# ReLU followed by a sum over the last axis

A Trainium2 kernel in raw Bass, and a series of changes to it. Each change is traced through the code, then its result is given.

The 16384 rows of `x` become 128 columns of `res` over 128 partitions: seven chunks of 16 columns go through three slots of `buf`, and a tail of 16 columns goes into slot 1 and, in part, into `seam`. For the first six chunks ScalarE applies ReLU in place and VectorE sums rows with `tensor_reduce`; a few rows there, and all later rows but the last two, are done whole by either engine with an accumulator output. The last rows are cut into pieces whose partial sums lie beside raw values in `seam`, so that one more pass over `seam` gives each row's total. SP issues every load and store; `s_in` orders loads before compute, `s_act` orders ScalarE before VectorE, `s_dve` frees a slot for its next load, and `s_half`, `s_seam` and `s_last` order the end. Column 0 is turned by a VectorE transpose so that its store is contiguous.

## The reference

~~~python
import numpy as np
def setup_inputs():
    batch, seq, dim = 32, 512, 1024
    return {
        "x": np.random.randn(batch, seq, dim).astype(np.float32),
    }
def reference(x: np.ndarray) -> np.ndarray:
    relu_x = np.maximum(x, 0)
    return np.sum(relu_x, axis=-1).astype(np.float32)
import numpy as _np_drawn
_drawn = setup_inputs
def setup_inputs():
    _np_drawn.random.seed(29391719)
    return _drawn()
~~~

## The kernel

This version passes the check below.

~~~python
import concourse.bass as bass
from concourse import mybir
P = 128
D = 1024
BIG = 16
NB = 3
REGIONS = [1, 111, 16]
CHUNKS = [[(0, 0, 1), (1, 0, 15)]] + [[(1, 16 * c + 15, 16)] for c in range(6)]
ACT_STEPS = [[16], [7, 9], [7, 9], [7, 9], [4, 5, 7], [3, 4, 5]]
DVE_STEPS = [[4, 4, 4, 4], [7, 3, 3, 3], [7, 3, 3, 3], [7, 4, 5], [4, 5, 7], [3, 4, 5]]
TAIL = [9, 4]
CUT = 784
HEAD = 320
SHARE = 176
def kernel_body(
    nc: bass.Bass,
    x: bass.AP,
    out: bass.AP,
):
    fp32 = mybir.dt.float32
    ALU = mybir.AluOpType
    AF = mybir.ActivationFunctionType
    X = mybir.AxisListType.X
    B, S, _ = x.shape
    J = B * S // P
    NBIG = len(CHUNKS)
    assert BIG * NBIG + sum(TAIL) + 3 == J == sum(REGIONS)
    xr = x.rearrange("b s d -> (b s) d")
    of = out.rearrange("b s -> (b s)")
    start = [sum(REGIONS[:i]) for i in range(len(REGIONS))]
    xv = [
        xr[P * s : P * (s + n), :].rearrange("(p j) d -> p j d", p=P)
        for s, n in zip(start, REGIONS)
    ]
    ov = [of[P * s : P * (s + n)].rearrange("(p j) -> p j", p=P) for s, n in zip(start, REGIONS)]
    buf = nc.alloc_sbuf_tensor("buf", [P, NB, BIG, D], fp32)
    w = D - CUT
    seam = nc.alloc_sbuf_tensor("seam", [P, 1 + w + HEAD + 2], fp32)
    res = nc.alloc_sbuf_tensor("res", [P, J], fp32)
    turned = nc.alloc_sbuf_tensor("turned", [P, 32], fp32)
    n_in = NBIG + len(TAIL) + 2
    s_in = [nc.alloc_semaphore(f"s_in{i}") for i in range(n_in)]
    s_act = nc.alloc_semaphore("s_act")
    s_dve = nc.alloc_semaphore("s_dve")
    s_fact = nc.alloc_semaphore("s_fact")
    s_fdve = nc.alloc_semaphore("s_fdve")
    s_half = nc.alloc_semaphore("s_half")
    s_seam = nc.alloc_semaphore("s_seam")
    s_last = nc.alloc_semaphore("s_last")
    s_turn = nc.alloc_semaphore("s_turn")
    s_store = nc.alloc_semaphore("s_store")
    s_out = nc.alloc_semaphore("s_out")
    sp, act, dve = nc.sync, nc.scalar, nc.vector
    NTWO = len(ACT_STEPS)
    done = [sum(map(len, DVE_STEPS[: c + 1])) for c in range(NTWO)]
    tb = NBIG % NB
    code = nc.main_func.blocks[0].instructions
    arrival = next(
        i
        for i, ins in enumerate(code)
        if ins.engine == mybir.EngineType.SP and type(ins).__name__ == "InstDrain"
    )
    for c in range(NBIG + 1):
        if c >= NB:
            sp.wait_ge(s_dve, done[c - NB])
        if c < NBIG:
            i = 0
            for g, j, n in CHUNKS[c]:
                sp.dma_start(
                    out=buf[:, c % NB, i : i + n, :], in_=xv[g][:, j : j + n, :]
                ).then_inc(s_in[c], 16)
                i += n
                if c == 0:
                    code.insert(arrival, code.pop())
                    arrival += 1
    r = 0
    tail = []
    for i, n in enumerate(TAIL):
        sp.dma_start(out=buf[:, tb, r : r + n, :], in_=xv[-1][:, r : r + n, :]).then_inc(
            s_in[NBIG + i], 16
        )
        tail.append((r, n, s_in[NBIG + i]))
        r += n
    rows = xv[-1].rearrange("p j d -> p (j d)")[:, r * D : (r + 3) * D]
    flat = buf[:, tb, r : r + 3, :].rearrange("p j d -> p (j d)")
    first, second = [(0, D + CUT), (2 * D + HEAD, 3 * D)]
    for k, (lo, hi) in enumerate((first, second)):
        sp.dma_start(out=flat[:, lo:hi], in_=rows[:, lo:hi]).then_inc(
            s_in[NBIG + len(TAIL) + k], 16
        )
    sp.dma_start(out=seam[:, 1 : 1 + w + HEAD], in_=rows[:, D + CUT : 2 * D + HEAD]).then_inc(s_seam, 16)
    sp.wait_ge(s_turn, 1)
    sp.dma_start(
        out=of[0:P].rearrange("(k q) -> k q", q=32), in_=turned[0:P:32, 0:32]
    ).then_inc(s_store, 16)
    sp.wait_ge(s_fact, 1)
    sp.wait_ge(s_fdve, 1)
    sp.wait_ge(s_in[-1], 16)
    sp.dma_start(out=ov[1][:, :], in_=res[:, start[1] : start[2]]).then_inc(s_store, 16)
    def on_act(t, acc):
        return act.activation(t, t, AF.Relu, accum_out=acc)
    def on_dve(t, acc):
        return dve.tensor_scalar(
            out=t, in0=t, scalar1=0.0, scalar2=None, op0=ALU.max, op1=ALU.add, accum_out=acc
        )
    def row(c, i):
        return buf[:, c % NB, i, :], res[:, c * BIG + i : c * BIG + i + 1]
    k = 0
    for c in range(NTWO):
        alone = BIG - sum(ACT_STEPS[c])
        act.wait_ge(s_in[c], 16 * len(CHUNKS[c]))
        r = 0
        ready = []
        for n in ACT_STEPS[c]:
            t = buf[:, c % NB, r : r + n, :]
            act.activation(t, t, AF.Relu).then_inc(s_act, 1)
            k += 1
            ready += [k] * n
            r += n
        for i in range(BIG - alone // 2, BIG):
            on_act(*row(c, i))
        if alone:
            dve.wait_ge(s_in[c], 16 * len(CHUNKS[c]))
            for i in range(BIG - alone, BIG - alone // 2):
                on_dve(*row(c, i))
        r = seen = 0
        for n in DVE_STEPS[c]:
            if ready[r + n - 1] > seen:
                seen = ready[r + n - 1]
                dve.wait_ge(s_act, seen)
            dve.tensor_reduce(
                out=res[:, c * BIG + r : c * BIG + r + n],
                in_=buf[:, c % NB, r : r + n, :],
                axis=X,
                op=ALU.add,
            ).then_inc(s_dve, 1)
            r += n
        if c == 1:
            dve.wait_ge(s_dve, done[c])
            dve.transpose(out=turned[:, :], in_=res[:, 0:32]).then_inc(s_turn, 1)
    j0 = NBIG * BIG
    for c in range(NTWO, NBIG):
        act.wait_ge(s_in[c], 16 * len(CHUNKS[c]))
        dve.wait_ge(s_in[c], 16 * len(CHUNKS[c]))
        for i in range(BIG):
            ins = (on_act if i % 2 else on_dve)(*row(c, i))
            if i >= BIG - 2:
                ins.then_inc(s_fact if i % 2 else s_fdve, 1)
    for r, n, s in tail:
        act.wait_ge(s, 16)
        dve.wait_ge(s, 16)
        for i in range(r, r + n):
            f = on_act if (i - r + n) % 2 else on_dve
            f(buf[:, tb, i, :], res[:, j0 + i : j0 + i + 1])
    lo, hi = first
    act.wait_ge(s_in[-2], 16)
    dve.wait_ge(s_in[-2], 16)
    on_act(flat[:, lo:D], res[:, J - 3 : J - 2])
    on_dve(flat[:, D:hi], seam[:, 0:1]).then_inc(s_half, 1)
    k = 1 + w
    lo, hi = second
    act.wait_ge(s_in[-1], 16)
    dve.wait_ge(s_in[-1], 16)
    on_act(flat[:, lo : lo + SHARE], seam[:, k + HEAD : k + HEAD + 1]).then_inc(s_seam, 1)
    on_dve(flat[:, lo + SHARE : hi], seam[:, k + HEAD + 1 : k + HEAD + 2]).then_inc(s_seam, 1)
    act.wait_ge(s_seam, 16 + 2)
    act.wait_ge(s_half, 1)
    on_act(seam[:, 0:k], res[:, J - 2 : J - 1]).then_inc(s_last, 1)
    dve.wait_ge(s_seam, 16 + 2)
    on_dve(seam[:, k : k + HEAD + 2], res[:, J - 1 : J]).then_inc(s_last, 1)
    sp.wait_ge(s_last, 2)
    sp.dma_start(out=ov[-1][:, :], in_=res[:, start[-1] : J]).then_inc(s_out, 16)
    sp.wait_ge(s_store, 16 * (len(REGIONS) - 1))
    sp.wait_ge(s_out, 16)
_INS = ['x']
_OUTS = [((32, 512), 'float32')]
def kernel(**inputs):
    import numpy as _np
    import concourse.bacc as _bacc
    from concourse import mybir as _mybir
    from concourse.bass_utils import run_bass_kernel_spmd as _run
    nc = _bacc.Bacc("TRN2", target_bir_lowering=False, num_devices=1)
    arrays, args = {}, []
    for name in _INS:
        a = _np.ascontiguousarray(inputs[name])
        if a.dtype.kind in "iu":
            a = a.astype(_np.int64)
        arrays[f"in_{name}_dram"] = a
        args.append(nc.dram_tensor(f"in_{name}_dram", a.shape, _mybir.dt.from_np(a.dtype), kind="ExternalInput").ap())
    for i, (shape, dtype) in enumerate(_OUTS):
        dt = _mybir.dt.from_np(_np.dtype(dtype))
        args.append(nc.dram_tensor(f"out_{i}_dram", shape, dt, kind="ExternalOutput").ap())
    kernel_body(nc, *args)
    r = _run(nc, [arrays], core_ids=[0])
    got = tuple(r.results[0][f"out_{i}_dram"] for i in range(len(_OUTS)))
    return got[0]
~~~

## The check

Each version is built for the chip and then run in the instruction-level simulator with its race detector on. The run must end, and the outputs must be finite and agree with the reference within bounds. A version can fail by a data race (a PSUM bank conflict among them), a semaphore race, a deadlock, NaN or inf, wrong values, a read of memory that it has not written, or a refusal by the build. The simulator fills memory that was never written with NaN and refuses most reads of bytes that still belong to an earlier tile.

## Change 1, to the kernel above

~~~diff
--- before.py
+++ after.py
@@ -7,11 +7,10 @@
 REGIONS = [1, 111, 16]
 CHUNKS = [[(0, 0, 1), (1, 0, 15)]] + [[(1, 16 * c + 15, 16)] for c in range(6)]
 ACT_STEPS = [[16], [7, 9], [7, 9], [7, 9], [4, 5, 7], [3, 4, 5]]
-DVE_STEPS = [[4, 4, 4, 4], [7, 3, 3, 3], [7, 3, 3, 3], [7, 4, 5], [4, 5, 7], [3, 4, 5]]
-TAIL = [9, 4]
-CUT = 784
-HEAD = 320
-SHARE = 176
+DVE_STEPS = [[4, 5, 7], [7, 4, 5], [7, 4, 5], [7, 4, 5], [4, 5, 7], [3, 4, 5]]
+TAIL = [8, 4, 2]
+CUT = 912
+HEAD = 256
 def kernel_body(
     nc: bass.Bass,
     x: bass.AP,
@@ -24,7 +23,7 @@
     B, S, _ = x.shape
     J = B * S // P
     NBIG = len(CHUNKS)
-    assert BIG * NBIG + sum(TAIL) + 3 == J == sum(REGIONS)
+    assert BIG * NBIG + sum(TAIL) + 2 == J == sum(REGIONS)
     xr = x.rearrange("b s d -> (b s) d")
     of = out.rearrange("b s -> (b s)")
     start = [sum(REGIONS[:i]) for i in range(len(REGIONS))]
@@ -35,10 +34,10 @@
     ov = [of[P * s : P * (s + n)].rearrange("(p j) -> p j", p=P) for s, n in zip(start, REGIONS)]
     buf = nc.alloc_sbuf_tensor("buf", [P, NB, BIG, D], fp32)
     w = D - CUT
-    seam = nc.alloc_sbuf_tensor("seam", [P, 1 + w + HEAD + 2], fp32)
+    seam = nc.alloc_sbuf_tensor("seam", [P, 2 + w + HEAD + 2], fp32)
     res = nc.alloc_sbuf_tensor("res", [P, J], fp32)
     turned = nc.alloc_sbuf_tensor("turned", [P, 32], fp32)
-    n_in = NBIG + len(TAIL) + 2
+    n_in = NBIG + len(TAIL) + 3
     s_in = [nc.alloc_semaphore(f"s_in{i}") for i in range(n_in)]
     s_act = nc.alloc_semaphore("s_act")
     s_dve = nc.alloc_semaphore("s_dve")
@@ -81,14 +80,14 @@
         )
         tail.append((r, n, s_in[NBIG + i]))
         r += n
-    rows = xv[-1].rearrange("p j d -> p (j d)")[:, r * D : (r + 3) * D]
-    flat = buf[:, tb, r : r + 3, :].rearrange("p j d -> p (j d)")
-    first, second = [(0, D + CUT), (2 * D + HEAD, 3 * D)]
-    for k, (lo, hi) in enumerate((first, second)):
+    rows = xv[-1].rearrange("p j d -> p (j d)")[:, r * D : (r + 2) * D]
+    flat = buf[:, tb, r : r + 2, :].rearrange("p j d -> p (j d)")
+    first, second, third = [(0, CUT), (D + D // 2, 2 * D), (D + HEAD, D + D // 2)]
+    for k, (lo, hi) in enumerate((first, second, third)):
         sp.dma_start(out=flat[:, lo:hi], in_=rows[:, lo:hi]).then_inc(
             s_in[NBIG + len(TAIL) + k], 16
         )
-    sp.dma_start(out=seam[:, 1 : 1 + w + HEAD], in_=rows[:, D + CUT : 2 * D + HEAD]).then_inc(s_seam, 16)
+    sp.dma_start(out=seam[:, 2 : 2 + w + HEAD], in_=rows[:, CUT : D + HEAD]).then_inc(s_seam, 16)
     sp.wait_ge(s_turn, 1)
     sp.dma_start(
         out=of[0:P].rearrange("(k q) -> k q", q=32), in_=turned[0:P:32, 0:32]
@@ -105,6 +104,8 @@
         )
     def row(c, i):
         return buf[:, c % NB, i, :], res[:, c * BIG + i : c * BIG + i + 1]
+    act.wait_ge(s_in[0], 16)
+    act.drain()
     k = 0
     for c in range(NTWO):
         alone = BIG - sum(ACT_STEPS[c])
@@ -150,21 +151,22 @@
         act.wait_ge(s, 16)
         dve.wait_ge(s, 16)
         for i in range(r, r + n):
-            f = on_act if (i - r + n) % 2 else on_dve
+            f = on_act if (i - r) % 2 else on_dve
             f(buf[:, tb, i, :], res[:, j0 + i : j0 + i + 1])
     lo, hi = first
+    act.wait_ge(s_in[-3], 16)
+    dve.wait_ge(s_in[-3], 16)
+    on_act(flat[:, lo : CUT // 2], seam[:, 0:1]).then_inc(s_half, 1)
+    on_dve(flat[:, CUT // 2 : hi], seam[:, 1:2]).then_inc(s_half, 1)
+    k = 2 + w
+    lo, hi = second
     act.wait_ge(s_in[-2], 16)
-    dve.wait_ge(s_in[-2], 16)
-    on_act(flat[:, lo:D], res[:, J - 3 : J - 2])
-    on_dve(flat[:, D:hi], seam[:, 0:1]).then_inc(s_half, 1)
-    k = 1 + w
-    lo, hi = second
-    act.wait_ge(s_in[-1], 16)
+    on_act(flat[:, lo:hi], seam[:, k + HEAD : k + HEAD + 1]).then_inc(s_seam, 1)
+    lo, hi = third
     dve.wait_ge(s_in[-1], 16)
-    on_act(flat[:, lo : lo + SHARE], seam[:, k + HEAD : k + HEAD + 1]).then_inc(s_seam, 1)
-    on_dve(flat[:, lo + SHARE : hi], seam[:, k + HEAD + 1 : k + HEAD + 2]).then_inc(s_seam, 1)
+    on_dve(flat[:, lo:hi], seam[:, k + HEAD + 1 : k + HEAD + 2]).then_inc(s_seam, 1)
     act.wait_ge(s_seam, 16 + 2)
-    act.wait_ge(s_half, 1)
+    act.wait_ge(s_half, 2)
     on_act(seam[:, 0:k], res[:, J - 2 : J - 1]).then_inc(s_last, 1)
     dve.wait_ge(s_seam, 16 + 2)
     on_dve(seam[:, k : k + HEAD + 2], res[:, J - 1 : J]).then_inc(s_last, 1)
~~~

This change recuts the tail into pieces of 8, 4 and 2 rows with two final rows split around `seam`, regroups `DVE_STEPS`, and makes ScalarE wait for 16 on `s_in[0]` and drain before its loop. Two things are to be checked: whether the partial sums and columns in `seam` cover each final row exactly once, and whether 16 on `s_in[0]` is a well-defined point given every DMA that increments it.

With `CUT = 912` and `HEAD = 256`, `w` is 112, `k` is 114 and `seam` has 372 columns. Row `J - 2` is flat 0–455 (ScalarE, column 0), 456–911 (VectorE, column 1) and 112 raw values in columns 2–113. Row `J - 1` is 256 raw values in columns 114–369, flat 1536–2047 in column 370 and flat 1280–1535 in column 371. Each element is covered once.

`CHUNKS[0]` has two entries, and both DMAs carry `.then_inc(s_in[c], 16)` with c = 0: the one-row load brings the count to 16, the fifteen-row load to 32. No wait separates them. The Trainium skill, page "DMA: Bandwidth & Descriptors", says that with two transfers in flight on one semaphore the later one's increments can fill the earlier one's count.

So `act.wait_ge(s_in[0], 16)` can be met by either DMA: a semaphore race. On a chip this would harm nothing, since the loop's wait for 32 still precedes the first read of `buf`.

Verdict: it fails with a semaphore race.

Result: the version failed with a semaphore race.

~~~text
SemaphoreRace: Activation (I-76) waits for semaphore $100 s_in0 >= 16, which can be met by SP (I-49) (incremented it to 16) and also by SP (I-50) (incremented it to 32): on hardware the wait may pass after either.
~~~

## Change 2, to the kernel above

~~~diff
--- before.py
+++ after.py
@@ -7,11 +7,10 @@
 REGIONS = [1, 111, 16]
 CHUNKS = [[(0, 0, 1), (1, 0, 15)]] + [[(1, 16 * c + 15, 16)] for c in range(6)]
 ACT_STEPS = [[16], [7, 9], [7, 9], [7, 9], [4, 5, 7], [3, 4, 5]]
-DVE_STEPS = [[4, 4, 4, 4], [7, 3, 3, 3], [7, 3, 3, 3], [7, 4, 5], [4, 5, 7], [3, 4, 5]]
-TAIL = [9, 4]
-CUT = 784
-HEAD = 320
-SHARE = 176
+DVE_STEPS = [[4, 5, 7], [7, 4, 5], [7, 4, 5], [7, 4, 5], [4, 5, 7], [3, 4, 5]]
+TAIL = [8, 4, 2]
+CUT = 912
+HEAD = 256
 def kernel_body(
     nc: bass.Bass,
     x: bass.AP,
@@ -24,7 +23,7 @@
     B, S, _ = x.shape
     J = B * S // P
     NBIG = len(CHUNKS)
-    assert BIG * NBIG + sum(TAIL) + 3 == J == sum(REGIONS)
+    assert BIG * NBIG + sum(TAIL) + 2 == J == sum(REGIONS)
     xr = x.rearrange("b s d -> (b s) d")
     of = out.rearrange("b s -> (b s)")
     start = [sum(REGIONS[:i]) for i in range(len(REGIONS))]
@@ -35,10 +34,10 @@
     ov = [of[P * s : P * (s + n)].rearrange("(p j) -> p j", p=P) for s, n in zip(start, REGIONS)]
     buf = nc.alloc_sbuf_tensor("buf", [P, NB, BIG, D], fp32)
     w = D - CUT
-    seam = nc.alloc_sbuf_tensor("seam", [P, 1 + w + HEAD + 2], fp32)
+    seam = nc.alloc_sbuf_tensor("seam", [P, 2 + w + HEAD + 2], fp32)
     res = nc.alloc_sbuf_tensor("res", [P, J], fp32)
     turned = nc.alloc_sbuf_tensor("turned", [P, 32], fp32)
-    n_in = NBIG + len(TAIL) + 2
+    n_in = NBIG + len(TAIL) + 3
     s_in = [nc.alloc_semaphore(f"s_in{i}") for i in range(n_in)]
     s_act = nc.alloc_semaphore("s_act")
     s_dve = nc.alloc_semaphore("s_dve")
@@ -61,6 +60,8 @@
         if ins.engine == mybir.EngineType.SP and type(ins).__name__ == "InstDrain"
     )
     for c in range(NBIG + 1):
+        if c == 1:
+            sp.wait_ge(s_in[0], 16)
         if c >= NB:
             sp.wait_ge(s_dve, done[c - NB])
         if c < NBIG:
@@ -81,14 +82,14 @@
         )
         tail.append((r, n, s_in[NBIG + i]))
         r += n
-    rows = xv[-1].rearrange("p j d -> p (j d)")[:, r * D : (r + 3) * D]
-    flat = buf[:, tb, r : r + 3, :].rearrange("p j d -> p (j d)")
-    first, second = [(0, D + CUT), (2 * D + HEAD, 3 * D)]
-    for k, (lo, hi) in enumerate((first, second)):
+    rows = xv[-1].rearrange("p j d -> p (j d)")[:, r * D : (r + 2) * D]
+    flat = buf[:, tb, r : r + 2, :].rearrange("p j d -> p (j d)")
+    first, second, third = [(0, CUT), (D + D // 2, 2 * D), (D + HEAD, D + D // 2)]
+    for k, (lo, hi) in enumerate((first, second, third)):
         sp.dma_start(out=flat[:, lo:hi], in_=rows[:, lo:hi]).then_inc(
             s_in[NBIG + len(TAIL) + k], 16
         )
-    sp.dma_start(out=seam[:, 1 : 1 + w + HEAD], in_=rows[:, D + CUT : 2 * D + HEAD]).then_inc(s_seam, 16)
+    sp.dma_start(out=seam[:, 2 : 2 + w + HEAD], in_=rows[:, CUT : D + HEAD]).then_inc(s_seam, 16)
     sp.wait_ge(s_turn, 1)
     sp.dma_start(
         out=of[0:P].rearrange("(k q) -> k q", q=32), in_=turned[0:P:32, 0:32]
@@ -150,21 +151,22 @@
         act.wait_ge(s, 16)
         dve.wait_ge(s, 16)
         for i in range(r, r + n):
-            f = on_act if (i - r + n) % 2 else on_dve
+            f = on_act if (i - r) % 2 else on_dve
             f(buf[:, tb, i, :], res[:, j0 + i : j0 + i + 1])
     lo, hi = first
+    act.wait_ge(s_in[-3], 16)
+    dve.wait_ge(s_in[-3], 16)
+    on_act(flat[:, lo : CUT // 2], seam[:, 0:1]).then_inc(s_half, 1)
+    on_dve(flat[:, CUT // 2 : hi], seam[:, 1:2]).then_inc(s_half, 1)
+    k = 2 + w
+    lo, hi = second
     act.wait_ge(s_in[-2], 16)
-    dve.wait_ge(s_in[-2], 16)
-    on_act(flat[:, lo:D], res[:, J - 3 : J - 2])
-    on_dve(flat[:, D:hi], seam[:, 0:1]).then_inc(s_half, 1)
-    k = 1 + w
-    lo, hi = second
-    act.wait_ge(s_in[-1], 16)
+    on_act(flat[:, lo:hi], seam[:, k + HEAD : k + HEAD + 1]).then_inc(s_seam, 1)
+    lo, hi = third
     dve.wait_ge(s_in[-1], 16)
-    on_act(flat[:, lo : lo + SHARE], seam[:, k + HEAD : k + HEAD + 1]).then_inc(s_seam, 1)
-    on_dve(flat[:, lo + SHARE : hi], seam[:, k + HEAD + 1 : k + HEAD + 2]).then_inc(s_seam, 1)
+    on_dve(flat[:, lo:hi], seam[:, k + HEAD + 1 : k + HEAD + 2]).then_inc(s_seam, 1)
     act.wait_ge(s_seam, 16 + 2)
-    act.wait_ge(s_half, 1)
+    act.wait_ge(s_half, 2)
     on_act(seam[:, 0:k], res[:, J - 2 : J - 1]).then_inc(s_last, 1)
     dve.wait_ge(s_seam, 16 + 2)
     on_dve(seam[:, k : k + HEAD + 2], res[:, J - 1 : J]).then_inc(s_last, 1)
~~~

This change recuts the tail and its last two rows, regroups `DVE_STEPS`, and makes SP wait for 16 on `s_in[0]` before it issues the second chunk. Two things are to be checked: whether SP's wait for 16 on `s_in[0]` names a definite state of the DMAs that increment it, and whether the `s_half` and `s_seam` counts order every partial sum before `seam` is read.

`CHUNKS[0]` lists `(0, 0, 1)` and `(1, 0, 15)`, and both loads end in `.then_inc(s_in[c], 16)` with c = 0. SP issues them back to back, so both can be in flight when SP reaches `sp.wait_ge(s_in[0], 16)` in the pass for c = 1. One load accounts for 0 to 16, the other for 16 to 32. Each load's sixteen engines post their own +1, so a count of 16 can hold increments of either load. The wait names no definite state: it is a semaphore race. On a chip it would do no damage, because SP goes on to load chunk 1 into slot 1, which nobody uses yet, and ScalarE still waits for 32.

At the end `s_half` gets one increment from each engine and ScalarE waits for 2 before it reads `seam[:, 0:k]`. `s_seam` gets 16 from the DMA and one from each engine, and both engines wait for 18. Those are full totals, so every partial sum is ordered. The version falls on SP's wait alone.

Verdict: it fails with a semaphore race.

Result: the version failed with a semaphore race.

~~~text
SemaphoreRace: SP (I-52) waits for semaphore $100 s_in0 >= 16, which can be met by SP (I-49) (incremented it to 16) and also by SP (I-50) (incremented it to 32): on hardware the wait may pass after either.
~~~

## Change 3, to the kernel above

~~~diff
--- before.py
+++ after.py
@@ -7,11 +7,10 @@
 REGIONS = [1, 111, 16]
 CHUNKS = [[(0, 0, 1), (1, 0, 15)]] + [[(1, 16 * c + 15, 16)] for c in range(6)]
 ACT_STEPS = [[16], [7, 9], [7, 9], [7, 9], [4, 5, 7], [3, 4, 5]]
-DVE_STEPS = [[4, 4, 4, 4], [7, 3, 3, 3], [7, 3, 3, 3], [7, 4, 5], [4, 5, 7], [3, 4, 5]]
-TAIL = [9, 4]
-CUT = 784
-HEAD = 320
-SHARE = 176
+DVE_STEPS = [[4, 5, 7], [7, 4, 5], [7, 4, 5], [7, 4, 5], [4, 5, 7], [3, 4, 5]]
+TAIL = [8, 4, 2]
+CUT = 912
+HEAD = 256
 def kernel_body(
     nc: bass.Bass,
     x: bass.AP,
@@ -24,7 +23,7 @@
     B, S, _ = x.shape
     J = B * S // P
     NBIG = len(CHUNKS)
-    assert BIG * NBIG + sum(TAIL) + 3 == J == sum(REGIONS)
+    assert BIG * NBIG + sum(TAIL) + 2 == J == sum(REGIONS)
     xr = x.rearrange("b s d -> (b s) d")
     of = out.rearrange("b s -> (b s)")
     start = [sum(REGIONS[:i]) for i in range(len(REGIONS))]
@@ -35,11 +34,12 @@
     ov = [of[P * s : P * (s + n)].rearrange("(p j) -> p j", p=P) for s, n in zip(start, REGIONS)]
     buf = nc.alloc_sbuf_tensor("buf", [P, NB, BIG, D], fp32)
     w = D - CUT
-    seam = nc.alloc_sbuf_tensor("seam", [P, 1 + w + HEAD + 2], fp32)
+    seam = nc.alloc_sbuf_tensor("seam", [P, 2 + w + HEAD + 2], fp32)
     res = nc.alloc_sbuf_tensor("res", [P, J], fp32)
     turned = nc.alloc_sbuf_tensor("turned", [P, 32], fp32)
-    n_in = NBIG + len(TAIL) + 2
+    n_in = NBIG + len(TAIL) + 3
     s_in = [nc.alloc_semaphore(f"s_in{i}") for i in range(n_in)]
+    s_row = nc.alloc_semaphore("s_row")
     s_act = nc.alloc_semaphore("s_act")
     s_dve = nc.alloc_semaphore("s_dve")
     s_fact = nc.alloc_semaphore("s_fact")
@@ -68,7 +68,7 @@
             for g, j, n in CHUNKS[c]:
                 sp.dma_start(
                     out=buf[:, c % NB, i : i + n, :], in_=xv[g][:, j : j + n, :]
-                ).then_inc(s_in[c], 16)
+                ).then_inc(s_in[c] if i or c else s_row, 16)
                 i += n
                 if c == 0:
                     code.insert(arrival, code.pop())
@@ -81,14 +81,14 @@
         )
         tail.append((r, n, s_in[NBIG + i]))
         r += n
-    rows = xv[-1].rearrange("p j d -> p (j d)")[:, r * D : (r + 3) * D]
-    flat = buf[:, tb, r : r + 3, :].rearrange("p j d -> p (j d)")
-    first, second = [(0, D + CUT), (2 * D + HEAD, 3 * D)]
-    for k, (lo, hi) in enumerate((first, second)):
+    rows = xv[-1].rearrange("p j d -> p (j d)")[:, r * D : (r + 2) * D]
+    flat = buf[:, tb, r : r + 2, :].rearrange("p j d -> p (j d)")
+    first, second, third = [(0, CUT), (D + D // 2, 2 * D), (D + HEAD, D + D // 2)]
+    for k, (lo, hi) in enumerate((first, second, third)):
         sp.dma_start(out=flat[:, lo:hi], in_=rows[:, lo:hi]).then_inc(
             s_in[NBIG + len(TAIL) + k], 16
         )
-    sp.dma_start(out=seam[:, 1 : 1 + w + HEAD], in_=rows[:, D + CUT : 2 * D + HEAD]).then_inc(s_seam, 16)
+    sp.dma_start(out=seam[:, 2 : 2 + w + HEAD], in_=rows[:, CUT : D + HEAD]).then_inc(s_seam, 16)
     sp.wait_ge(s_turn, 1)
     sp.dma_start(
         out=of[0:P].rearrange("(k q) -> k q", q=32), in_=turned[0:P:32, 0:32]
@@ -105,10 +105,11 @@
         )
     def row(c, i):
         return buf[:, c % NB, i, :], res[:, c * BIG + i : c * BIG + i + 1]
+    act.wait_ge(s_row, 16)
     k = 0
     for c in range(NTWO):
         alone = BIG - sum(ACT_STEPS[c])
-        act.wait_ge(s_in[c], 16 * len(CHUNKS[c]))
+        act.wait_ge(s_in[c], 16)
         r = 0
         ready = []
         for n in ACT_STEPS[c]:
@@ -120,7 +121,7 @@
         for i in range(BIG - alone // 2, BIG):
             on_act(*row(c, i))
         if alone:
-            dve.wait_ge(s_in[c], 16 * len(CHUNKS[c]))
+            dve.wait_ge(s_in[c], 16)
             for i in range(BIG - alone, BIG - alone // 2):
                 on_dve(*row(c, i))
         r = seen = 0
@@ -140,8 +141,8 @@
             dve.transpose(out=turned[:, :], in_=res[:, 0:32]).then_inc(s_turn, 1)
     j0 = NBIG * BIG
     for c in range(NTWO, NBIG):
-        act.wait_ge(s_in[c], 16 * len(CHUNKS[c]))
-        dve.wait_ge(s_in[c], 16 * len(CHUNKS[c]))
+        act.wait_ge(s_in[c], 16)
+        dve.wait_ge(s_in[c], 16)
         for i in range(BIG):
             ins = (on_act if i % 2 else on_dve)(*row(c, i))
             if i >= BIG - 2:
@@ -150,21 +151,22 @@
         act.wait_ge(s, 16)
         dve.wait_ge(s, 16)
         for i in range(r, r + n):
-            f = on_act if (i - r + n) % 2 else on_dve
+            f = on_act if (i - r) % 2 else on_dve
             f(buf[:, tb, i, :], res[:, j0 + i : j0 + i + 1])
     lo, hi = first
+    act.wait_ge(s_in[-3], 16)
+    dve.wait_ge(s_in[-3], 16)
+    on_act(flat[:, lo : CUT // 2], seam[:, 0:1]).then_inc(s_half, 1)
+    on_dve(flat[:, CUT // 2 : hi], seam[:, 1:2]).then_inc(s_half, 1)
+    k = 2 + w
+    lo, hi = second
     act.wait_ge(s_in[-2], 16)
-    dve.wait_ge(s_in[-2], 16)
-    on_act(flat[:, lo:D], res[:, J - 3 : J - 2])
-    on_dve(flat[:, D:hi], seam[:, 0:1]).then_inc(s_half, 1)
-    k = 1 + w
-    lo, hi = second
-    act.wait_ge(s_in[-1], 16)
+    on_act(flat[:, lo:hi], seam[:, k + HEAD : k + HEAD + 1]).then_inc(s_seam, 1)
+    lo, hi = third
     dve.wait_ge(s_in[-1], 16)
-    on_act(flat[:, lo : lo + SHARE], seam[:, k + HEAD : k + HEAD + 1]).then_inc(s_seam, 1)
-    on_dve(flat[:, lo + SHARE : hi], seam[:, k + HEAD + 1 : k + HEAD + 2]).then_inc(s_seam, 1)
+    on_dve(flat[:, lo:hi], seam[:, k + HEAD + 1 : k + HEAD + 2]).then_inc(s_seam, 1)
     act.wait_ge(s_seam, 16 + 2)
-    act.wait_ge(s_half, 1)
+    act.wait_ge(s_half, 2)
     on_act(seam[:, 0:k], res[:, J - 2 : J - 1]).then_inc(s_last, 1)
     dve.wait_ge(s_seam, 16 + 2)
     on_dve(seam[:, k : k + HEAD + 2], res[:, J - 1 : J]).then_inc(s_last, 1)
~~~

This change recuts the tail, gives chunk 0's first-row DMA its own semaphore `s_row`, and lowers the chunk waits to 16. Two things are to be checked: whether ScalarE's waits on `s_row` and `s_in[0]` together cover all sixteen rows of chunk 0, and whether VectorE's reads of chunk 0 are ordered after both loads through `s_act`.

In chunk 0 the first DMA has i = 0 and c = 0, so `s_in[c] if i or c else s_row` picks `s_row`; the second has i = 1 and picks `s_in[0]`. Each semaphore therefore gets 16 from exactly one DMA. ScalarE waits for `s_row` at 16, which is row 0, and then for `s_in[0]` at 16, which is rows 1–15, before its single 16-row activation. Chunks 1–6 have one DMA each, so 16 is their full count too.

`ACT_STEPS[0]` is `[16]`, so `alone` is 0 and VectorE has no direct wait on chunk 0. `ready` holds 1 for all sixteen rows, and the first reduction waits for `s_act` at 1. That increment comes from the activation which followed both loads, so both are ordered before VectorE.

The new tail also adds up: 8 + 4 + 2 + 2 = 16 rows, `n_in` is 13 with `s_in[10]` to `s_in[12]` for the three pieces, and `seam` has 372 columns with 18 on `s_seam` and 2 on `s_half`.

Verdict: it passes the check.

Result: the version passed the check.

## Change 4, on top of change 3

This one passes the check and is taken as given; some later changes start from it.

~~~diff
--- before.py
+++ after.py
@@ -141,8 +141,8 @@
             dve.transpose(out=turned[:, :], in_=res[:, 0:32]).then_inc(s_turn, 1)
     j0 = NBIG * BIG
     for c in range(NTWO, NBIG):
-        act.wait_ge(s_in[c], 16)
-        dve.wait_ge(s_in[c], 16)
+        act.wait_ge(s_in[c], 16 * len(CHUNKS[c]))
+        dve.wait_ge(s_in[c], 16 * len(CHUNKS[c]))
         for i in range(BIG):
             ins = (on_act if i % 2 else on_dve)(*row(c, i))
             if i >= BIG - 2:
~~~

## Change 5, on top of change 3

~~~diff
--- before.py
+++ after.py
@@ -105,7 +105,6 @@
         )
     def row(c, i):
         return buf[:, c % NB, i, :], res[:, c * BIG + i : c * BIG + i + 1]
-    act.wait_ge(s_row, 16)
     k = 0
     for c in range(NTWO):
         alone = BIG - sum(ACT_STEPS[c])
~~~

This change removes ScalarE's wait for 16 on `s_row` ahead of the chunk loop. Two things are to be checked: whether 16 on `s_in[0]` establishes that every row read by ScalarE's first activation on `buf` has landed, and whether VectorE's reductions of chunk 0, which wait on `s_act`, are ordered after the DMA that increments `s_row`.

Row 0 of chunk 0 is loaded by the DMA on `s_row`, rows 1–15 by the DMA on `s_in[0]`. SP issues the row-0 load first: `arrival += 1` keeps the pair in order. Both span 128 partitions, so each is spread over all sixteen engines. The Trainium skill, page "DMA: Bandwidth & Descriptors", says that an engine consumes a ring's descriptors in order and that each engine's semaphore increment is a strongly ordered write, which lands only after every earlier write from that engine. Sixteen on `s_in[0]` needs one increment from each of the sixteen engines, and each of those engines has by then finished its share of row 0. `act.wait_ge(s_in[c], 16)` thus covers all sixteen rows that the first activation reads.

VectorE's first reduction of chunk 0 waits for `s_act` at 1, which the activation raises on completion after reading and rewriting rows 0–15 in place. The row-0 load precedes the `s_in[0]` count, that count precedes the activation, and the activation precedes the reductions. No other line waits on `s_row`, so nothing is left unsatisfied.

Verdict: it passes the check.

Result: the version passed the check.

## Change 6, on top of change 4

~~~diff
--- before.py
+++ after.py
@@ -39,7 +39,6 @@
     turned = nc.alloc_sbuf_tensor("turned", [P, 32], fp32)
     n_in = NBIG + len(TAIL) + 3
     s_in = [nc.alloc_semaphore(f"s_in{i}") for i in range(n_in)]
-    s_row = nc.alloc_semaphore("s_row")
     s_act = nc.alloc_semaphore("s_act")
     s_dve = nc.alloc_semaphore("s_dve")
     s_fact = nc.alloc_semaphore("s_fact")
@@ -68,7 +67,7 @@
             for g, j, n in CHUNKS[c]:
                 sp.dma_start(
                     out=buf[:, c % NB, i : i + n, :], in_=xv[g][:, j : j + n, :]
-                ).then_inc(s_in[c] if i or c else s_row, 16)
+                ).then_inc(s_in[c], 16)
                 i += n
                 if c == 0:
                     code.insert(arrival, code.pop())
@@ -105,11 +104,10 @@
         )
     def row(c, i):
         return buf[:, c % NB, i, :], res[:, c * BIG + i : c * BIG + i + 1]
-    act.wait_ge(s_row, 16)
     k = 0
     for c in range(NTWO):
         alone = BIG - sum(ACT_STEPS[c])
-        act.wait_ge(s_in[c], 16)
+        act.wait_ge(s_in[c], 16 * len(CHUNKS[c]))
         r = 0
         ready = []
         for n in ACT_STEPS[c]:
@@ -121,7 +119,7 @@
         for i in range(BIG - alone // 2, BIG):
             on_act(*row(c, i))
         if alone:
-            dve.wait_ge(s_in[c], 16)
+            dve.wait_ge(s_in[c], 16 * len(CHUNKS[c]))
             for i in range(BIG - alone, BIG - alone // 2):
                 on_dve(*row(c, i))
         r = seen = 0
~~~

This change removes `s_row`, puts both chunk 0 DMAs back on `s_in[0]`, and restores `16 * len(CHUNKS[c])` in the waits of the first loop. Two things are to be checked: whether ScalarE's wait on `s_in[0]` requires both loads of chunk 0 in full, and whether the VectorE wait in the `if alone:` branch matches what its chunk's `s_in[c]` receives.

Both loads of chunk 0 now end in `.then_inc(s_in[c], 16)`, so `s_in[0]` rises by 16 for row 0 and by 16 for rows 1–15, to 32 in all. ScalarE waits for `16 * len(CHUNKS[c])`, and `CHUNKS[0]` has two entries, so it waits for 32. That is the whole of both counts: no part of either load can be missing. No line waits for an intermediate value of `s_in[0]`. `s_row` is gone from the allocation, the increment and the wait together.

`alone` is `BIG - sum(ACT_STEPS[c])`, which is 0 for chunks 0–4 and 16 - 12 = 4 for chunk 5. Only chunk 5 enters the branch; it has one entry in `CHUNKS`, so VectorE waits for 16 on `s_in[5]`, and one DMA supplies 16. VectorE then reads rows 12 and 13 and ScalarE rows 14 and 15, all after that load. For chunk 0 VectorE is ordered by `s_act` at 1, which follows the wait for 32.

Verdict: it passes the check.

Result: the version passed the check.

## Change 7, on top of change 3

~~~diff
--- before.py
+++ after.py
@@ -61,6 +61,8 @@
         if ins.engine == mybir.EngineType.SP and type(ins).__name__ == "InstDrain"
     )
     for c in range(NBIG + 1):
+        if c == 1:
+            sp.wait_ge(s_row, 16)
         if c >= NB:
             sp.wait_ge(s_dve, done[c - NB])
         if c < NBIG:
@@ -105,6 +107,7 @@
         )
     def row(c, i):
         return buf[:, c % NB, i, :], res[:, c * BIG + i : c * BIG + i + 1]
+    act.preload_act_table(AF.Relu)
     act.wait_ge(s_row, 16)
     k = 0
     for c in range(NTWO):
~~~

This change makes SP wait for 16 on `s_row` before issuing the second chunk and calls `act.preload_act_table(AF.Relu)` before ScalarE's own wait on `s_row`. Two things are to be checked: whether the DMA that increments `s_row` is issued ahead of SP's wait in SP's instruction stream, and whether the preload leaves the `AF.Relu` table in place for ScalarE's first activation.

Chunk 0's DMAs are appended in the pass for c = 0 and moved by `code.insert(arrival, code.pop())` to a place ahead of SP's first drain. `sp.wait_ge(s_row, 16)` is emitted in the pass for c = 1, so it stands behind both. The one-row load is the only DMA on `s_row` and supplies 16; once issued it needs nothing further from SP. The wait is therefore met, and SP goes on to chunk 1. ScalarE waits for the same 16, and a wait with `wait_ge` does not lower the count, so both engines pass.

Every activation in the kernel, by `act.activation` or `on_act`, uses `AF.Relu`, the function given to `act.preload_act_table`. The Trainium skill, page "ScalarE: Activation LUTs", says that relu is present in every table set, and that an activation works from the set that is active. No activation asks for another function, so no switch comes between the preload and the first use. ScalarE then waits on `s_row` and `s_in[0]`, 16 each, before it reads `buf`.

Verdict: it passes the check.

Result: the version passed the check.

## Change 8, to the kernel above

~~~diff
--- before.py
+++ after.py
@@ -35,11 +35,12 @@
     ov = [of[P * s : P * (s + n)].rearrange("(p j) -> p j", p=P) for s, n in zip(start, REGIONS)]
     buf = nc.alloc_sbuf_tensor("buf", [P, NB, BIG, D], fp32)
     w = D - CUT
-    seam = nc.alloc_sbuf_tensor("seam", [P, 1 + w + HEAD + 2], fp32)
+    seam = nc.alloc_sbuf_tensor("seam", [P, 2 + w + HEAD + 2], fp32)
     res = nc.alloc_sbuf_tensor("res", [P, J], fp32)
     turned = nc.alloc_sbuf_tensor("turned", [P, 32], fp32)
-    n_in = NBIG + len(TAIL) + 2
+    n_in = NBIG + len(TAIL) + 3
     s_in = [nc.alloc_semaphore(f"s_in{i}") for i in range(n_in)]
+    s_row = nc.alloc_semaphore("s_row")
     s_act = nc.alloc_semaphore("s_act")
     s_dve = nc.alloc_semaphore("s_dve")
     s_fact = nc.alloc_semaphore("s_fact")
@@ -61,6 +62,8 @@
         if ins.engine == mybir.EngineType.SP and type(ins).__name__ == "InstDrain"
     )
     for c in range(NBIG + 1):
+        if c == 1:
+            sp.wait_ge(s_row, 16)
         if c >= NB:
             sp.wait_ge(s_dve, done[c - NB])
         if c < NBIG:
~~~

This change widens `seam` by one column, adds one semaphore to `s_in`, allocates `s_row`, and makes SP wait for 16 on `s_row` before the second chunk. Two things are to be checked: whether some instruction raises `s_row` to 16, and whether the waits on `s_in[-1]` and `s_in[-2]` still name the semaphores that the `second` and `first` DMAs increment.

Every `then_inc` on a load names an `s_in` entry or `s_seam`; the other increments go to `s_seam`, `s_act`, `s_dve`, `s_fact`, `s_fdve`, `s_half`, `s_last`, `s_turn`, `s_store` and `s_out`. None names `s_row`. SP issues chunk 0's two loads and then meets `sp.wait_ge(s_row, 16)` with the count at 0, before it has issued chunk 1.

ScalarE gets 32 on `s_in[0]`, runs its one activation and raises `s_act` to 1. VectorE makes its four reductions and raises `s_dve` to 4. ScalarE now waits for 16 on `s_in[1]`, which only SP's unissued load could supply; VectorE waits for `s_act` at 2, which only ScalarE's next activation could supply. SP waits for a count nobody adds to, so all three stand still.

`n_in` is 7 + 2 + 3 = 12, while the loads use `s_in[0]` to `s_in[10]`. `s_in[-2]` now names `second`'s semaphore and `s_in[-1]` one that nothing raises. That second fault is not reached, since it lies after the last chunk.

Verdict: it deadlocks.

Result: the version deadlocked.

~~~text
DeadlockException: Deadlock detected!
simulate(): machine quiescent with 28 timeline(s) still parked — deadlock:
  core 0 I-100: parked on DeviceAcquire { device: Engine { engine: DVE, component: WAIT_STAGE }, role: OTHER, parts: DeviceParts { mask: 65535, mode: 0 } }
  core 0 I-102: parked on DeviceAcquire { device: Engine { engine: Activation, component: WAIT_STAGE }, role: OTHER, parts: DeviceParts { mask: 65535, mode: 0 } }
  core 0 I-103: parked on DeviceAcquire { device: Engine { engine: Activation, component: WAIT_STAGE }, role: OTHER, parts: DeviceParts { mask: 65535, mode: 0 } }
  core 0 I-105: parked on DeviceAcquire { device: Engine { engine: DVE, component: WAIT_STAGE }, role: OTHER, parts: DeviceParts { mask: 65535, mode: 0 } }
[cut]
~~~

## Change 9, on top of change 4

~~~diff
--- before.py
+++ after.py
@@ -7,10 +7,12 @@
 REGIONS = [1, 111, 16]
 CHUNKS = [[(0, 0, 1), (1, 0, 15)]] + [[(1, 16 * c + 15, 16)] for c in range(6)]
 ACT_STEPS = [[16], [7, 9], [7, 9], [7, 9], [4, 5, 7], [3, 4, 5]]
-DVE_STEPS = [[4, 5, 7], [7, 4, 5], [7, 4, 5], [7, 4, 5], [4, 5, 7], [3, 4, 5]]
+DVE_STEPS = [[16], [7, 4, 5], [7, 4, 5], [7, 4, 5], [4, 5, 7], [3, 4, 5]]
 TAIL = [8, 4, 2]
 CUT = 912
-HEAD = 256
+HEAD = 224
+MID = 400
+SHARE = 416
 def kernel_body(
     nc: bass.Bass,
     x: bass.AP,
@@ -34,12 +36,12 @@
     ov = [of[P * s : P * (s + n)].rearrange("(p j) -> p j", p=P) for s, n in zip(start, REGIONS)]
     buf = nc.alloc_sbuf_tensor("buf", [P, NB, BIG, D], fp32)
     w = D - CUT
-    seam = nc.alloc_sbuf_tensor("seam", [P, 2 + w + HEAD + 2], fp32)
+    seam = nc.alloc_sbuf_tensor("seam", [P, 2 + w + HEAD + 3], fp32)
     res = nc.alloc_sbuf_tensor("res", [P, J], fp32)
     turned = nc.alloc_sbuf_tensor("turned", [P, 32], fp32)
+    spill = nc.alloc_psum_tensor("spill", [P, D], fp32)
     n_in = NBIG + len(TAIL) + 3
     s_in = [nc.alloc_semaphore(f"s_in{i}") for i in range(n_in)]
-    s_row = nc.alloc_semaphore("s_row")
     s_act = nc.alloc_semaphore("s_act")
     s_dve = nc.alloc_semaphore("s_dve")
     s_fact = nc.alloc_semaphore("s_fact")
@@ -68,7 +70,7 @@
             for g, j, n in CHUNKS[c]:
                 sp.dma_start(
                     out=buf[:, c % NB, i : i + n, :], in_=xv[g][:, j : j + n, :]
-                ).then_inc(s_in[c] if i or c else s_row, 16)
+                ).then_inc(s_in[c], 16)
                 i += n
                 if c == 0:
                     code.insert(arrival, code.pop())
@@ -83,7 +85,7 @@
         r += n
     rows = xv[-1].rearrange("p j d -> p (j d)")[:, r * D : (r + 2) * D]
     flat = buf[:, tb, r : r + 2, :].rearrange("p j d -> p (j d)")
-    first, second, third = [(0, CUT), (D + D // 2, 2 * D), (D + HEAD, D + D // 2)]
+    first, second, third = [(0, CUT), (D + MID, 2 * D), (D + HEAD, D + MID)]
     for k, (lo, hi) in enumerate((first, second, third)):
         sp.dma_start(out=flat[:, lo:hi], in_=rows[:, lo:hi]).then_inc(
             s_in[NBIG + len(TAIL) + k], 16
@@ -97,19 +99,24 @@
     sp.wait_ge(s_fdve, 1)
     sp.wait_ge(s_in[-1], 16)
     sp.dma_start(out=ov[1][:, :], in_=res[:, start[1] : start[2]]).then_inc(s_store, 16)
-    def on_act(t, acc):
-        return act.activation(t, t, AF.Relu, accum_out=acc)
-    def on_dve(t, acc):
+    def on_act(t, acc, to=None):
+        return act.activation(t if to is None else to, t, AF.Relu, accum_out=acc)
+    def on_dve(t, acc, to=None):
         return dve.tensor_scalar(
-            out=t, in0=t, scalar1=0.0, scalar2=None, op0=ALU.max, op1=ALU.add, accum_out=acc
+            out=t if to is None else to,
+            in0=t,
+            scalar1=0.0,
+            scalar2=None,
+            op0=ALU.max,
+            op1=ALU.add,
+            accum_out=acc,
         )
     def row(c, i):
         return buf[:, c % NB, i, :], res[:, c * BIG + i : c * BIG + i + 1]
-    act.wait_ge(s_row, 16)
     k = 0
     for c in range(NTWO):
         alone = BIG - sum(ACT_STEPS[c])
-        act.wait_ge(s_in[c], 16)
+        act.wait_ge(s_in[c], 16 * len(CHUNKS[c]))
         r = 0
         ready = []
         for n in ACT_STEPS[c]:
@@ -121,7 +128,7 @@
         for i in range(BIG - alone // 2, BIG):
             on_act(*row(c, i))
         if alone:
-            dve.wait_ge(s_in[c], 16)
+            dve.wait_ge(s_in[c], 16 * len(CHUNKS[c]))
             for i in range(BIG - alone, BIG - alone // 2):
                 on_dve(*row(c, i))
         r = seen = 0
@@ -161,15 +168,17 @@
     k = 2 + w
     lo, hi = second
     act.wait_ge(s_in[-2], 16)
-    on_act(flat[:, lo:hi], seam[:, k + HEAD : k + HEAD + 1]).then_inc(s_seam, 1)
+    on_act(flat[:, lo : lo + SHARE], seam[:, k + HEAD : k + HEAD + 1]).then_inc(s_seam, 1)
+    dve.wait_ge(s_in[-2], 16)
+    on_dve(flat[:, lo + SHARE : hi], seam[:, k + HEAD + 1 : k + HEAD + 2]).then_inc(s_seam, 1)
     lo, hi = third
     dve.wait_ge(s_in[-1], 16)
-    on_dve(flat[:, lo:hi], seam[:, k + HEAD + 1 : k + HEAD + 2]).then_inc(s_seam, 1)
-    act.wait_ge(s_seam, 16 + 2)
+    on_dve(flat[:, lo:hi], seam[:, k + HEAD + 2 : k + HEAD + 3]).then_inc(s_seam, 1)
+    act.wait_ge(s_seam, 16 + 3)
     act.wait_ge(s_half, 2)
     on_act(seam[:, 0:k], res[:, J - 2 : J - 1]).then_inc(s_last, 1)
-    dve.wait_ge(s_seam, 16 + 2)
-    on_dve(seam[:, k : k + HEAD + 2], res[:, J - 1 : J]).then_inc(s_last, 1)
+    dve.wait_ge(s_seam, 16 + 3)
+    on_dve(seam[:, k : k + HEAD + 3], res[:, J - 1 : J]).then_inc(s_last, 1)
     sp.wait_ge(s_last, 2)
     sp.dma_start(out=ov[-1][:, :], in_=res[:, start[-1] : J]).then_inc(s_out, 16)
     sp.wait_ge(s_store, 16 * (len(REGIONS) - 1))
~~~

This change reduces chunk 0 in one VectorE step, removes `s_row`, splits the last row into three partial sums in `seam`, allocates `spill`, and adds a `to` argument to the helpers. Two things are to be checked: whether ScalarE's wait on `s_in[0]` covers both chunk 0 loads, and whether the three partials fit `seam` and are counted by `s_seam` before both final sums.

Both loads of chunk 0 increment `s_in[0]` by 16, and ScalarE waits for `16 * len(CHUNKS[c])`, which is 32. `DVE_STEPS[0]` is `[16]`, so VectorE makes one reduction after `s_act` reaches 1. `done` becomes 1, 4, 7, 10, 13, 16: SP's first slot wait asks for 1, and the transpose waits for 4, the total of chunks 0 and 1.

`w` is 112 and `HEAD` 224, so `seam` has 2 + 112 + 224 + 3 = 341 columns and `k` is 114. Row `J - 1` is 224 raw values in columns 114–337, flat 1424–1839 by ScalarE in column 338, flat 1840–2047 by VectorE in column 339, and flat 1248–1423 in column 340. These cover 1024–2047 once, and `seam[:, k : k + HEAD + 3]` ends at column 340. `s_seam` receives 16 + 1 + 2 = 19, and both engines wait for 19; `s_half` is raised to 2 for columns 0 and 1.

`spill` takes 4 KiB of a 16 KiB PSUM partition, and no call passes `to`, so it is never accessed.

Verdict: it passes the check.

Result: the version passed the check.

## Change 10, to the kernel above

~~~diff
--- before.py
+++ after.py
@@ -35,10 +35,11 @@
     ov = [of[P * s : P * (s + n)].rearrange("(p j) -> p j", p=P) for s, n in zip(start, REGIONS)]
     buf = nc.alloc_sbuf_tensor("buf", [P, NB, BIG, D], fp32)
     w = D - CUT
-    seam = nc.alloc_sbuf_tensor("seam", [P, 1 + w + HEAD + 2], fp32)
+    seam = nc.alloc_sbuf_tensor("seam", [P, 2 + w + HEAD + 3], fp32)
     res = nc.alloc_sbuf_tensor("res", [P, J], fp32)
     turned = nc.alloc_sbuf_tensor("turned", [P, 32], fp32)
-    n_in = NBIG + len(TAIL) + 2
+    aside = nc.alloc_psum_tensor("aside", [P, 4 * D], fp32)
+    n_in = NBIG + len(TAIL) + 3
     s_in = [nc.alloc_semaphore(f"s_in{i}") for i in range(n_in)]
     s_act = nc.alloc_semaphore("s_act")
     s_dve = nc.alloc_semaphore("s_dve")
~~~

This change widens `seam` by two columns, allocates a PSUM tensor `aside` of `4 * D` fp32 columns, and adds one semaphore to `s_in`. Two things are to be checked: whether `aside` fits in a PSUM partition, and whether the waits on `s_in[-1]` and `s_in[-2]` still name the semaphores that the `second` and `first` DMAs increment.

`aside` has 4 * 1024 fp32 columns, 16384 bytes per partition. A PSUM partition holds eight banks of 2 KiB, which is the same 16384 bytes, and the kernel has no other PSUM tensor. It fits and no instruction uses it. `seam` grows from 563 to 565 columns, and the last two stay unused.

`n_in` is 7 + 2 + 3 = 12, while the loads are as they were: chunks on `s_in[0]` to `s_in[6]`, the tail on 7 and 8, `first` on `s_in[9]`, `second` on `s_in[10]`. Counted from the end, `s_in[-2]` is now `s_in[10]`, and `s_in[-1]` is `s_in[11]`, which no instruction increments.

ScalarE passes `s_in[-2]`, sums `flat[:, lo:D]` and meets `act.wait_ge(s_in[-1], 16)` at 0. VectorE raises `s_half` to 1 and meets the same wait. SP gets past `s_fact` and `s_fdve` and stops at its wait on `s_in[-1]`, before the store of `ov[1]`. `s_seam` stays at 16 of 18 and `s_last` at 0. SP has only stores left, so nothing can raise `s_in[11]`: deadlock.

Verdict: it deadlocks.

Result: the version deadlocked.

~~~text
DeadlockException: Deadlock detected!
simulate(): machine quiescent with 6 timeline(s) still parked — deadlock:
  Core 0: DVE is stuck at I-175 (TensorScalarPtr, kernel.py:104): s_in11 (Sem111) is 0 and must be >= 16. Nothing found on this core adds to it.
  Core 0: ACT is stuck at I-174 (Activation, kernel.py:102): s_in11 (Sem111) is 0 and must be >= 16. Nothing found on this core adds to it.
  Core 0: SP is stuck at I-72 (DMACopy, kernel.py:100): s_in11 (Sem111) is 0 and must be >= 16. Nothing found on this core adds to it.
~~~
